# A change to a kernel

A Trainium2 kernel in raw Bass. Each change is traced through the code before it is run; then its result is given, and at the end why.

## The inputs

From the reference program:

~~~python
D_MODEL = 1024
BATCH = 1
SEQ = 1024
DEPTH = 1
DEC_BATCH = 1
DEC_SEQ = 256
PAST_LEN = 128
D_MIX = D_MODEL
HY_WIDTH = D_MIX // 2
HY_STREAMS = 3
SHORT_CONV = 3
FILT_BANDS = 16
FILT_EMB = 1 + 2 * FILT_BANDS
FILT_HIDDEN = 64
DECAY_TARGET = 1e-2
FAST_DECAY_PCT = 0.3
SLOW_DECAY_PCT = 1.5
N_HEADS = 8
QK_NOPE = 64
QK_ROPE = 32
QK_DIM = QK_NOPE + QK_ROPE
V_DIM = 64
MLA_WIDTH = N_HEADS * V_DIM
Q_LORA = 256
KV_LORA = 128
ROPE_THETA = 10000.0
Q_BLOCK = 128
D_FF = 4 * D_MODEL
PLE_DIM = 256
EPS = 1e-6
IN_COLS = HY_STREAMS * HY_WIDTH + Q_LORA + KV_LORA + QK_ROPE
kernel_name = "hymba_hyena_mla_encoder"
F32 = jnp.float32
~~~

The reference program's inputs, by name, type and shape:

~~~text
x_prompt: float32 [1, 1024, 1024]
x_sample: float32 [1, 256, 1024]
p_prompt: float32 [1, 1, 1024, 256]
p_sample: float32 [1, 1, 256, 256]
attn_norm_w: float32 [1, 1024]
w_in: float32 [1, 1024, 1952]
conv_w: float32 [1, 3, 1536]
conv_b: float32 [1, 1536]
filt_w1: float32 [1, 33, 64]
filt_b1: float32 [1, 64]
filt_freq: float32 [1, 64]
filt_w2: float32 [1, 64, 64]
filt_b2: float32 [1, 64]
filt_w3: float32 [1, 64, 1024]
filt_bias: float32 [1, 512]
q_a_norm_w: float32 [1, 256]
w_q_b: float32 [1, 256, 768]
kv_a_norm_w: float32 [1, 128]
w_kv_b: float32 [1, 128, 1024]
q_norm_w: float32 [1, 96]
k_norm_w: float32 [1, 96]
hy_out_norm_w: float32 [1, 512]
mla_out_norm_w: float32 [1, 512]
w_out: float32 [1, 1024, 1024]
mlp_norm_w: float32 [1, 1024]
w_mlp1: float32 [1, 1024, 4096]
w_mlp2: float32 [1, 4096, 1024]
w_ple_gate: float32 [1, 1024, 1024]
w_ple_proj: float32 [1, 256, 1024]
ple_norm_w: float32 [1, 1024]
~~~

## The kernel

This version passes the check below. Parts that the changes do not touch are left out, as marked.

~~~python
import math
from contextlib import ExitStack
import numpy as np
import concourse.bass as bass
from concourse import mybir
F32 = mybir.dt.float32
F32R = mybir.dt.float32r
ALU = mybir.AluOpType
ACT = mybir.ActivationFunctionType
AX = mybir.AxisListType
P = 128
D = 1024
LP, LS = 1024, 256
T = LP + LS
KD = D // P
HW = 512
CT = HW // P
NH, ROPE, QK = 8, 32, 96
EPS = 1e-6
BANK = 512
TOKENS = [(0, 512), (512, 512), (1024, 256)]
TZ = T + 1
SEG = [(0, 0, LP), (LP + 1, LP, LS)]
TURNS = 9
SAMPLE = 4
TILE = [0, 1, 2, 3, 8, 4, 5, 6, 7]
PAIR = [(0, 0), (0, 1), (1, 0), (1, 1), (2, 0), (3, 0), (3, 1), (4, 0), (4, 1)]
LAST = [1, 3, 4, 6, 8]
PAIR_COL = [0, 256, LP + 1, 512, 768]
STEP_OF = {(0, True): 0, (0, False): 1, (1, True): 2, (1, False): 3, (2, False): 4, (2, True): 5}
VALUE_TURN = {0: 0, 2: 1, 1: 2}
B_IN = 0
B_ATT = B_IN + 16
B_OUT = B_ATT + 7
B_MLP = B_OUT + 8
NPROD = 16 * 7 + 4 * 28
THREE = 12
B_PLE = B_MLP + NPROD
B_GATE = B_PLE + 2
B_END = B_GATE + 8
J_IN = 0
J_ATT = J_IN + 16
J_HY = J_ATT
J_MLA = J_HY + 8
J_MLP = J_MLA + 8
J_PLE = J_MLP + NPROD
J_GATE = J_PLE + 8
# ... lines 48 to 55 stand in the diff
          ("kr_norm", 1), ("filt_b1", 1), ("filt_freq", 1), ("filt_b2", 1), ("eps", 1)]
PCOL, _n = {}, 0
for _name, _w in PARAMS:
    PCOL[_name] = _n
    _n += _w
NPARAM = _n
TURN = float(np.nextafter(np.float32(2 * math.pi), np.float32(0)))
GROUPS = 10
ORDER = [1, 9, 0, 5, 3, 7, 2, 8, 4, 6]
YMAP = [2, 3, 18, 19, 8, 12, 0, 1, 10, 14, 4, 5, 11, 15, 6, 7, 9, 13, 16, 17]
class Steps:
    def __init__(self, eng, sem):
        self.eng, self.sem, self.start, self.count = eng, sem, 0, 0
    def did(self, ins):
        ins.then_inc(self.sem, 1)
        self.count += 1
    def settle(self, but=0):
        self.eng.wait_ge(self.sem, self.start + self.count - but)
    def link(self, ins):
        self.did(ins)
        self.settle()
    def enter(self, i, per):
        self.before, self.per = self.start + self.count, per
        self.start, self.count = i * per + self.before, 0
    def leave(self, times):
        assert self.count == self.per, (self.count, self.per)
        self.start, self.count = self.before + times * self.per, 0
def build(nc, A, OUT):
    with ExitStack() as ctx:
        def sem(name):
            return ctx.enter_context(nc.semaphore(name))
        SLAB = 212448
        ctx.enter_context(nc.sbuf_tensor("slab", [P, SLAB // 4], F32))
        BASE = 16512
        def at(name, cols, offset, dt=F32, parts=P):
            assert offset % 32 == 0 and offset + 4 * cols <= SLAB - 32, (name, offset + 4 * cols)
            return nc.alloc_sbuf_tensor_at(name, [parts, cols], dt, offset=BASE + offset)
        TB, GB = 4 * T, 4 * BANK
        PRM, LSUM, NMAX, CON, RING = 0, 384, 704, 736, 1760
        R1 = RING + 6 * 4096
        R2 = R1 + 16 * TB
        ZB = -(-CT * 4 * TZ // 32) * 32
        R3 = R2 + 2 * ZB
        R4 = R3 + 4 * TB
        prm = at("prm", NPARAM, PRM)
        lsum = at("lsum", 10 * NH, LSUM)
        nmax = at("nmax", 4, NMAX)
        con = at("con", 2 * P, CON)
        qms = at("qms", 20, R4 + 8 * TB + 224)
        mhalf = at("mhalf", 10, R4 + 8 * TB + 320)
        root = at("root", 20, R4 + 8 * TB)
        rinv = at("rinv", 20, R4 + 8 * TB + 96)
        gmax = at("gmax", 4, R4 + 8 * TB + 192)
# ... lines 109 to 241 left out
        ps = ctx.enter_context(nc.psum_tensor("ps", [P, 8 * BANK], F32))
# ... lines 243 to 245 left out
        def bank(k, n=BANK):
# ... lines 247 to 257 left out
        mm_done, acc_free = sem("mm_done"), sem("acc_free")
# ... lines 259 to 295 left out
        side_mm, side_free, res_ready = sem("side_mm"), sem("side_free"), sem("res_ready")
# ... lines 297 to 302 left out
        n_sq, n_sum, n_rt, n_hi, n_lo = [sem(n) for n in ("n_sq", "n_sum", "n_rt", "n_hi", "n_lo")]
# ... lines 304 to 314 left out
        def first_source(kk, c):
            tile, h = {B11: (T1, 0), B21: (B22, 0), T3: (T1, 1), T2: (T4, 0), T4: (T4, 1), T1: (T1, 1), B22: (B22, 1)}[c]
# ... lines 317 to 330 left out
        def product_done(i):
            return J_MLP + i + 1
# ... lines 333 to 381 left out
        def _(sp):
# ... lines 383 to 399 left out
            def load_key_scale(j):
                if j >= 3:
                    sp.wait_ge(c_f, 6 * j - 6)
                elif j == 1:
                    sp.wait_ge(acc_free, J_IN + 16)
# ... lines 405 to 472 left out
            sp.wait_ge(acc_free, J_IN + 10)
# ... lines 474 to 486 left out
            sp.wait_ge(acc_free, J_IN + 11)
# ... lines 488 to 494 left out
            sp.wait_ge(acc_free, J_IN + 12)
# ... lines 496 to 542 left out
            load_next(B_OUT, B_OUT % 2)
            load_next(B_OUT + 1, (B_OUT + 1) % 2)
            for k in range(3):
                sp.wait_ge(n_sq, k + 1)
                sp.wait_ge(n_lo, k + 1)
# ... lines 548 to 553 left out
            sp.wait_ge(n_lo, CT)
            sp.wait_ge(n_sq, CT)
            sp.dma_start(tok(X, 3), tok(A["xT"], 3)).then_inc(x_in[3], 16)
            load_next(B_OUT + 2, B_OUT % 2)
            load_next(B_OUT + 3, (B_OUT + 1) % 2)
# ... lines 559 to 568 left out
            for b in range(B_OUT + 4, B_OUT + 8):
                load_next(b, b % 2)
            def store_x(j):
                sp.wait_ge(acc_free, J_MLA + j + 1)
# ... lines 573 to 585 left out
            sp.wait_ge(w_lo, B_OUT + 7)
# ... lines 587 to 589 left out
            sp.wait_ge(w_lo, B_OUT + 8)
# ... lines 591 to 593 left out
            sp.wait_ge(mm_done, J_MLA + KD)
# ... lines 595 to 661 left out
            for c in range(1, 4):
                for kind, q in ((1, 3), (2, 4), (0, 5), (3, 6)):
                    sp.wait_ge(n_lo, operand_lo_done(4 * (7 * (c - 1) + q) + 3))
# ... lines 665 to 686 left out
        def _(act):
            fn = nc.scalar.activation
            def split(b, free=None):
                act.wait_ge(w_loaded[b % 2], 16 * ((b if b < B_MLP else b - NPROD) // 2 + 1))
                if free is not None:
                    act.wait_ge(*free)
                fn(wh[b % 2][:, :], wst[b % 2][:, :], ACT.Copy).then_inc(w_hi, 1)
# ... lines 694 to 713 left out
            def middle_tap(i):
                act.wait_ge(acc_free, J_IN + i + 1)
# ... lines 716 to 737 left out
            def split_at(i):
                split(B_IN + i, (mm_done, J_IN + i - 1))
            act.wait_ge(half_ready, 1)
            fn(gmax[:, 0:1], mhalf[:, 0:1], ACT.Sin)
            split(B_IN)
# ... lines 743 to 750 left out
            split(B_IN + 1)
# ... lines 752 to 783 left out
            act.wait_ge(acc_free, J_IN + 8)
            fn(hraw[:, 0:T], acc(J_IN + 8), ACT.Identity, scale=par("kv_a")).then_inc(acc_free, 1)
# ... lines 786 to 794 left out
            def query_latent(k):
# ... lines 796 to 803 left out
                act.wait_ge(acc_free, J_IN + 10 + k)
                fn(hraw[:, 0:T], acc(J_IN + 10 + k), ACT.Identity, scale=par("q_a", k)).then_inc(acc_free, 1)
# ... lines 806 to 950 left out
            for n in range(TURNS * NH):
# ... lines 952 to 978 left out
                if n == 66:
                    split(B_OUT, (v_mm, 12))
# ... lines 981 to 984 left out
            split(B_OUT + 1, (pq_mm, 24))
# ... lines 986 to 996 left out
            split(B_OUT + 2, (mm_done, J_HY + 2))
            act.wait_ge(turned, 4)
            fn(fact[:, :], bank(7, P)[0:80, :], ACT.Copy).then_inc(rows_ready, 1)
            split(B_OUT + 3, (mm_done, J_HY + 4))
            for k in range(CT):
                mixer_hi(k)
            split(B_OUT + 4, (mm_done, J_HY + 6))
            split(B_OUT + 5, (mm_done, J_HY + 8))
            def x_part(k):
                fn(xh[k], tok(X, k), ACT.Copy).then_inc(n_hi, 1)
            def scale_x(j):
                m, kk = MORD[j], j // 2
                act.wait_ge(acc_free, J_MLA + j + 1)
                name = combo[B22 if j % 2 else T1][kk]
# ... lines 1011 to 1025 left out
            def first_hi(kk, c):
                if c in (B11, B21):
                    act.wait_ge(x_scaled, 2 * kk + (1 if c == B11 else 3 if kk == 3 else 2))
                else:
                    act.wait_ge(t_add, added(kk, {T3: 0, T2: 1, T4: 3, T1: 3, B22: 3}[c]))
                if c in (T4, T1, B22):
                    act.wait_ge(n_lo, KD + COUNT[kk, {T4: T2, T1: B11, B22: B21}[c]])
                elif kk == 3:
                    act.wait_ge(mm_done, J_MLA + KD)
                fn(hi_of(combo[c][kk]), first_source(kk, c), ACT.Copy).then_inc(n_hi, 1)
            def weight_hi(i):
                if i < 2:
                    act.wait_ge(mm_done, J_MLA + 6)
                elif i < 4:
                    act.wait_ge(mm_done, J_MLA + 8)
                else:
                    act.wait_ge(mm_done, product_done(i - 4))
                if i < 112:
                    n, q = i // 7, i % 7
                    if q in (0, 2):
                        act.wait_ge(*w1_loaded(2 * n))
                    elif q == 4:
                        act.wait_ge(*w1_loaded(2 * n + 1))
                    else:
                        act.wait_ge(s_add, S_ADD + 4 * n + {3: 1, 1: 2, 5: 3, 6: 4}[q])
                    f1, f2 = wraw[2 * n % 3], wraw[(2 * n + 1) % 3]
                    src = [f1[:, 0:BANK], s2_, f1[:, BANK:1024], s3_, f2[:, BANK:1024], s1_, s4_][q]
                else:
                    c, q, p = (i - 112) // 28, (i - 112) % 28 // 4, i % 4
                    if q < 2:
                        act.wait_ge(*w2_loaded(c, p, False))
                    elif q == 4:
                        act.wait_ge(*w2_loaded(c, p, True))
                    else:
                        act.wait_ge(s_add, second_sum(c, {2: 4 + 2 * p, 3: p, 5: 12 + p, 6: 5 + 2 * p}[q]))
                    f1, f2 = w2a[p], w2b[p]
                    src = [f1[:, 0:BANK], f1[:, BANK:1024], w2tmp[p % 2], f1[:, 0:BANK], f2[:, BANK:1024],
                           f2[:, 0:BANK], f1[:, BANK:1024]][q]
                fn(ring[i % 4][0][:, :], src, ACT.Copy).then_inc(w_hi, 1)
            def first_product_out(n):
                act.wait_ge(mm_done, product_done(7 * n))
                if n >= 2:
                    act.wait_ge(h_out[n % 2], H_OUT + 64 * (n // 2))
                elif n:
                    act.wait_ge(n_sum, 6)
                fn(two(raw(parts[n % 2][0], 0)), slot(7 * n), ACT.Copy).then_inc(p1_read, 1)
            def hidden_square(n, at_, tile):
                act.wait_ge(h_v, 4 * n + at_)
                fn(raw(*tile), raw(*tile), ACT.Square).then_inc(h_hi, 1)
            def second_hi(j, kk):
                c, q = j // 7, j % 7
                if j >= 3:
                    act.wait_ge(mm_done, product_done(112 + 4 * (j - 3) + 3))
                else:
                    act.wait_ge(mm_done, product_done(105 + (3, 3, 5)[j]))
                a, b = hid[kk]
                if q in (0, 1, 6):
                    kind = {0: 0, 1: 2, 6: 3}[q]
                    act.wait_ge(h_in[kind], H_IN + 64 * (c + 1))
                else:
                    act.wait_ge(t_add, second_added(c, {3: 0, 2: 1, 4: 2, 5: 3}[q], kk))
# ... lines 1087 to 1120 stand in the diff
            weight_hi(5)
            square_late(6)
            for kk in range(1, 4):
                first_hi(kk, B22)
            weight_hi(6)
            square_late(7)
            for i in range(1, 112):
                n, q = i // 7, i % 7
                a, b = parts[n % 2]
                if q == 1 and n:
                    first_product_out(n)
                if i > 3:
                    weight_hi(i + 3)
                if i == 9:
                    side_root(0, D)
                if i == 10:
                    act.wait_ge(turned, 5)
                    fn(rrow[:, :], bank(6, P)[0:10, :], ACT.Copy).then_inc(rows_ready, 1)
                if i in (13, 14):
                    for at_, tile in enumerate(((parts[i - 13][1], 1), (parts[i - 13][0], 0), (parts[i - 13][1], 0),
                                                (parts[i - 13][0], 1))):
                        hidden_square(i - 13, at_ + 1, tile)
                if n > 1 and q == 3:
                    hidden_square(n, 1, (b, 1))
                if n > 1 and q == 5:
                    hidden_square(n, 2, (a, 0))
                if n > 1 and q == 6:
                    hidden_square(n, 3, (b, 0))
                if n > 2 and q == 0:
                    hidden_square(n - 1, 4, (parts[(n - 1) % 2][0], 1))
                if i in (109, 110):
                    for kk in range(2):
                        second_hi(0, 2 * (i - 109) + kk)
            for i in range(112):
                if i == 0:
                    hidden_square(15, 4, (parts[1][0], 1))
                if i + 3 < 112:
                    weight_hi(112 + i + 3)
                if i < 2:
                    for kk in range(2):
                        second_hi(1, 2 * i + kk)
                if i == 4:
                    for kk in range(4):
                        second_hi(2, kk)
                if 4 <= i < 104:
                    second_hi(i // 4 + 2, i % 4)
                if i == 106:
                    act.wait_ge(pst_in, 32)
                    act.wait_ge(n_lo, operand_lo_done(111))
                    act.wait_ge(ps_read, PS_READ + 112 + 92)
                    for k in range(2):
                        fn(xh[6 + k], pst[k][:, :], ACT.Copy).then_inc(h_hi, 1)
            split(B_PLE, (mm_done, product_done(222)))
            split(B_PLE + 1, (mm_done, product_done(223)))
            for m in range(KD):
# ... lines 1176 to 1182 left out
                act.wait_ge(acc_free, J_PLE - NPROD + m)
                fn(pp[m], acc(J_PLE + m + 1), ACT.Copy).then_inc(acc_free, 1)
                if m in (3, 7):
                    split(B_GATE + m // 4, (mm_done, J_PLE + m + 1))
# ... lines 1187 to 1190 left out
            for m in range(KD):
# ... lines 1192 to 1195 left out
                act.wait_ge(acc_free, j - NPROD)
# ... lines 1197 to 1200 left out
                if m < 7:
                    fn(dsq[:, :], acc(j + 1), ACT.Sigmoid).then_inc(acc_free, 1)
                else:
                    for c, (o, n) in enumerate(TOKENS):
                        act.wait_ge(mm_done, j + 1 + c)
                        fn(dsq[:, o:o + n], acc(j + 1)[:, o:o + n], ACT.Sigmoid).then_inc(acc_free, 1)
                if m < 6:
                    split(B_GATE + 2 + m, (mm_done, j + 1))
        @block.gpsimd
        def _(pool):
# ... lines 1211 to 1213 left out
            G.tensor_tensor(rxi[:, :], msx[:, :], mhalf[:, :], ALU.pow).then_inc(rxi_ready, 1)
            pool.wait_ge(kv_var, 1)
            G.tensor_tensor(kvf[:, :], kvv[:, :], mhalf[:, :], ALU.pow).then_inc(kvf_ready, 1)
            def operand_lo(j, i, key):
                o, n, _, _ = CHUNK[i]
                step = operand_step(j, i, key)
                pool.wait_ge(c_hi, step + 1)
                hi, lo = (kh, kl) if key else (qh, ql)
                G.tensor_tensor(lo[j % 2][:, o:o + n], cfc[step % 2][:, 0:n], hi[j % 2][:, o:o + n].bitcast(F32),
                                ALU.subtract).then_inc(c_lo, 1)
            def query_scale(j):
                pool.wait_ge(qs_ev, j + 1)
                if j == 0:
                    pool.wait_ge(half_ready, 1)
                if j >= 2:
                    pool.wait_ge(s_exp, TURNS * (j - 1))
                G.tensor_tensor(rinv[:, j % 2 * 10:j % 2 * 10 + 10], qms[:, j % 2 * 10:j % 2 * 10 + 10],
                                mhalf[:, :], ALU.pow).then_inc(rinv_ready, 1)
            for i in range(3):
                operand_lo(0, i, True)
            for i in range(3):
                operand_lo(0, i, False)
            query_scale(0)
            for j in range(1, NH):
                for i in range(2):
                    operand_lo(j, i, True)
                    operand_lo(j, i, False)
                operand_lo(j, 2, False)
                query_scale(j)
                operand_lo(j, 2, True)
            pool.wait_ge(norm_var, 1)
            G.tensor_tensor(hpow[:, :], hvar[:, :], mhalf[:, :], ALU.pow).then_inc(norm_pow, 1)
            pool.wait_ge(norm_var, 2)
            G.tensor_tensor(opow[:, :], ovar[:, :], mhalf[:, :], ALU.pow).then_inc(norm_pow, 1)
            def first_weights(n, late):
                f1, f2 = wraw[2 * n % 3], wraw[(2 * n + 1) % 3]
                a11, a12, a21, a22 = f1[:, 0:BANK], f1[:, BANK:1024], f2[:, 0:BANK], f2[:, BANK:1024]
                if not late:
                    pool.wait_ge(*w1_loaded(2 * n))
                    pool.wait_ge(*w1_loaded(2 * n + 1))
                    if n:
                        pool.wait_ge(w_lo, weight_lo(7 * n - 7 + 3))
                        pool.wait_ge(s_add, S_ADD + 4 * n)
                    else:
                        pool.wait_ge(x_in[6], 48)
                        pool.wait_ge(x_scaled, 6)
                    G.tensor_tensor(s3_, a11, a21, ALU.subtract).then_inc(s_add, 1)
                    pool.wait_ge(s_add, S_ADD + 4 * n + 1)
                    G.tensor_tensor(s2_, a22, s3_, ALU.subtract).then_inc(s_add, 1)
                else:
                    if n:
                        pool.wait_ge(w_lo, weight_lo(7 * n - 7 + 6))
# ... lines 1266 to 1271 stand in the diff
            first_weights(0, False)
            first_weights(0, True)
            for n in range(1, 16):
                first_weights(n, False)
                first_weights(n, True)
            def second_add(c, kind, kk):
                a, b = hid[kk]
                if kind == 0:
                    pool.wait_ge(h_in[1], H_IN + 64 * (c + 1))
                    pool.wait_ge(h_in[3], H_IN + 64 * (c + 1))
                    G.tensor_tensor(raw(a, 1), raw(b, 1), raw(a, 1), ALU.subtract).then_inc(t_add, 1)
                elif kind == 1:
                    pool.wait_ge(n_lo, operand_lo_done(28 * c + kk))
                    pool.wait_ge(t_add, second_added(c, 0, kk))
                    G.tensor_tensor(raw(a, 0), raw(a, 1), raw(a, 0), ALU.add).then_inc(t_add, 1)
                elif kind == 2:
                    pool.wait_ge(n_lo, operand_lo_done(28 * c + 4 + kk))
                    pool.wait_ge(t_add, second_added(c, 1, kk))
                    G.tensor_tensor(raw(b, 0), raw(b, 0), raw(a, 0), ALU.subtract).then_inc(t_add, 1)
                else:
                    pool.wait_ge(n_lo, operand_lo_done(28 * c + 8 + kk))
                    G.tensor_tensor(raw(a, 0), raw(b, 1), raw(a, 0), ALU.subtract).then_inc(t_add, 1)
            def second_weights(c, kind, p):
                f1, f2 = w2a[p], w2b[p]
                a11, a12, a21, a22 = f1[:, 0:BANK], f1[:, BANK:1024], f2[:, 0:BANK], f2[:, BANK:1024]
                at_ = 112 + 28 * c
                if kind == 3:
                    pool.wait_ge(*w2_loaded(c, p, True))
                    pool.wait_ge(w_lo, weight_lo(at_ + p))
                    G.tensor_tensor(a11, a11, a21, ALU.subtract).then_inc(s_add, 1)
                elif kind == 2:
                    if p >= 2:
                        pool.wait_ge(w_lo, weight_lo(at_ + 8 + p - 2))
                    elif c:
                        pool.wait_ge(w_lo, weight_lo(at_ - 28 + 8 + p + 2))
                    else:
                        pool.wait_ge(h_out[1], H_OUT + 64 * 8)
                    pool.wait_ge(s_add, second_sum(c, p))
                    G.tensor_tensor(w2tmp[p % 2], a22, a11, ALU.subtract).then_inc(s_add, 1)
                elif kind == 4:
                    pool.wait_ge(w_lo, weight_lo(at_ + 4 + p))
                    pool.wait_ge(s_add, second_sum(c, 4 + 2 * p))
                    G.tensor_tensor(a12, a12, w2tmp[p % 2], ALU.subtract).then_inc(s_add, 1)
                else:
                    pool.wait_ge(s_add, second_sum(c, p))
                    G.tensor_tensor(a21, a21, a22, ALU.add).then_inc(s_add, 1)
            for c in range(4):
                for kk in range(4):
                    second_add(c, 0, kk)
                for kk in range(4):
                    second_add(c, 1, kk)
                for p in range(4):
# ... lines 1324 to 1337 left out
        def _(dve):
            V = nc.vector
            st = Steps(dve, dve_step)
            def split(b, slot):
                dve.wait_ge(w_hi, b + 1)
                V.tensor_tensor(wl[slot][:, :], wst[slot][:, :], wh[slot][:, :].bitcast(F32),
                                ALU.subtract).then_inc(w_lo, 1)
# ... lines 1345 to 1386 left out
            def lows(i):
                if i >= 2:
                    split(B_IN + i, i % 2)
# ... lines 1390 to 1398 left out
            def normed(i):
# ... lines 1400 to 1402 left out
                if i == 12:
                    dve.wait_ge(acc_free, J_IN + 12)
                for c, o, n in SEG:
                    tt(hraw[:, 1 + c:1 + c + n], acc(J_IN + i)[:, o:o + n], rx[:, o:o + n], ALU.mult)
                tell(acc_free)
# ... lines 1408 to 1511 left out
            split(B_IN, 0)
# ... lines 1513 to 1517 left out
            split(B_IN + 1, 1)
# ... lines 1519 to 1590 left out
            dve.wait_ge(acc_free, J_IN + 9)
# ... lines 1592 to 1594 left out
            tell(acc_free)
# ... lines 1596 to 1879 left out
            def hyena_lo(k):
                dve.wait_ge(n_hi, k + 1)
                V.scalar_tensor_tensor(hyl[k], hyr[k][:, :], par("hy_norm", k), hyh[k][:, :].bitcast(F32),
                                       ALU.mult, ALU.subtract).then_inc(n_lo, 1)
# ... lines 1884 to 1900 left out
            for n in range(TURNS * NH):
# ... lines 1902 to 1932 left out
                if n == 67:
                    split(B_OUT, B_OUT % 2)
# ... lines 1935 to 1940 left out
            split(B_OUT + 1, (B_OUT + 1) % 2)
            dve.wait_ge(s_exp, TURNS * NH)
            dve.wait_ge(o_ev, 40)
            def mixer_lo(k):
# ... lines 1945 to 1949 left out
                ins.then_inc(n_lo, 1)
# ... lines 1951 to 1963 left out
            def hyena_residual(m):
# ... lines 1965 to 1968 left out
                V.tensor_tensor(prod[m % 2][:, :], acc(j), rhy[:, :], ALU.mult).then_inc(acc_free, 1)
                dve.wait_ge(acc_free, j + 1)
                dve.wait_ge(x_in[m], 32)
                V.tensor_tensor(tok(X, m), tok(X, m), prod[m % 2][:, :], ALU.add).then_inc(res_ready, 1)
            def mla_residual(q):
                j, m = J_MLA + q, MORD[q]
                dve.wait_ge(mm_done, j + 1)
                dve.wait_ge(res_ready, m + 1)
                V.tensor_tensor(tok(X, m), tok(X, m), acc(j), ALU.add).then_inc(acc_free, 1)
                dve.wait_ge(acc_free, j + 1)
# ... lines 1979 to 1982 left out
            split(B_OUT + 2, B_OUT % 2)
# ... lines 1984 to 1993 left out
            split(B_OUT + 3, (B_OUT + 1) % 2)
# ... lines 1995 to 2004 left out
            split(B_OUT + 4, B_OUT % 2)
            hyena_residual(6)
            hyena_residual(7)
            split(B_OUT + 5, (B_OUT + 1) % 2)
            def x_part(k):
                dve.wait_ge(n_hi, KD + 28 + 112 + k + 1)
                V.tensor_tensor(xl[k], tok(X, k), xh[k].bitcast(F32), ALU.subtract).then_inc(n_lo, 1)
# ... lines 2012 to 2015 left out
            def first_lo(kk, c):
                name = combo[c][kk]
                dve.wait_ge(n_hi, KD + COUNT[kk, c])
                V.tensor_tensor(lo_of(name), first_source(kk, c), hi_of(name).bitcast(F32), ALU.subtract).then_inc(n_lo, 1)
            def first_add(kk, c):
                b11, b12 = raw(combo[T1][kk], 0), raw(combo[T1][kk], 1)
                b21, b22 = raw(combo[B22][kk], 0), raw(combo[B22][kk], 1)
                t2, t4 = raw(combo[T4][kk], 0), raw(combo[T4][kk], 1)
                if c == T3:
# ... lines 2025 to 2028 left out
                elif c == T2:
                    name = combo[T4][kk]
# ... lines 2031 to 2034 left out
                elif c == T4:
                    dve.wait_ge(t_add, added(kk, 1))
                    V.tensor_tensor(t4, b21, t2, ALU.subtract).then_inc(t_add, 1)
                else:
                    dve.wait_ge(n_lo, KD + COUNT[kk, T3])
                    V.tensor_tensor(b12, b22, t2, ALU.subtract).then_inc(t_add, 1)
            def weight_low(i):
                if i < 112:
                    n, q = i // 7, i % 7
                    f1, f2 = wraw[2 * n % 3], wraw[(2 * n + 1) % 3]
                    src = [f1[:, 0:BANK], s2_, f1[:, BANK:1024], s3_, f2[:, BANK:1024], s1_, s4_][q]
                else:
                    q, p = (i - 112) % 28 // 4, i % 4
                    f1, f2 = w2a[p], w2b[p]
                    src = [f1[:, 0:BANK], f1[:, BANK:1024], w2tmp[p % 2], f1[:, 0:BANK], f2[:, BANK:1024],
                           f2[:, 0:BANK], f1[:, BANK:1024]][q]
                h, l = ring[i % 4]
                dve.wait_ge(w_hi, weight_lo(i))
                V.tensor_tensor(l[:, :], src, h[:, :].bitcast(F32), ALU.subtract).then_inc(w_lo, 1)
# ... lines 2054 to 2095 left out
            def second_lo(j, kk):
                q = j % 7
                a, b = hid[kk]
                dve.wait_ge(n_hi, operand_lo_done(4 * j + kk))
                src = [raw(a, 0), raw(b, 0), raw(a, 0), raw(a, 1), raw(b, 0), raw(a, 0), raw(b, 1)][q]
                name = buf[j % 3][kk]
                V.tensor_tensor(lo_of(name), src, hi_of(name).bitcast(F32), ALU.subtract).then_inc(n_lo, 1)
            def output_sum(i):
                c, q, p = i // 28, i % 28 // 4, i % 4
                base = PS_READ + 112
                dve.wait_ge(mm_done, product_done(112 + i))
                x11, x12 = tok(X, p)[:, 0:HALF], tok(X, p)[:, HALF:T]
                x21, x22 = tok(X, 4 + p)[:, 0:HALF], tok(X, 4 + p)[:, HALF:T]
                s16 = raw(*first_sum[p])
                if i >= 4:
                    dve.wait_ge(ps_read, base + i - 3)
                if c == 0 and i == 0:
                    dve.wait_ge(n_lo, operand_lo_done(0))
                if c == 0 and q in (1, 3, 5):
                    for g in {1: (0,), 3: (2, 3), 5: (1,)}[q]:
                        dve.wait_ge(x_in[g], 48 + 64 + (16 if g == MORD[6] else 0))
                def add(x):
                    return V.tensor_tensor(two(x), two(x), slot(112 + i), ALU.add)
                if q == 0:
                    if c:
                        add(s16)
                    else:
                        V.tensor_copy(two(s16), slot(112 + i)).then_inc(ps_read, 1)
                        return
                    add(x11).then_inc(ps_read, 1)
                elif q == 3:
                    add(x22)
                    add(x21).then_inc(ps_read, 1)
                elif q == 5:
                    add(x22)
                    add(x12).then_inc(ps_read, 1)
                else:
                    add({1: x11, 2: s16, 4: x21, 6: x12}[q]).then_inc(ps_read, 1)
                if c == 3 and q in (2, 4, 5) or c == 0 and q == 1:
                    dve.wait_ge(ps_read, base + i + 1)
                    x = {1: x11, 2: x12, 4: x21, 5: x22}[q]
                    st.link(V.tensor_tensor(x, x, s16, ALU.add))
            def held_hidden(n):
                a, b = parts[n]
                dve.wait_ge(r_in, R_IN + 16)
                for tile, h in (((b, 1), 0), ((a, 0), 0), ((b, 0), 1), ((a, 1), 1)):
                    hidden_part(tile, h)
            def late_square(j):
                add_square(j, (n_sq, 8 + j + 1), raw(late_x[j - 5][0]))
            for j in range(KD):
                mla_residual(j)
                if j == 2:
                    add_square(1, (n_sq, 8 + 2))
                if j in (4, 5):
# ... lines 2150 to 2175 stand in the diff
            product_out(1)
# ... lines 2177 to 2185 stand in the diff
            first_lo(2, T1)
            first_lo(3, T1)
            product_out(3)
            weight_low(6)
            for kk in range(1, 4):
                first_lo(kk, B22)
            product_out(4)
            weight_low(7)
            late_square(6)
            for i in range(5, 112):
                if i > 5:
                    product_out(i - 1)
                weight_low(i + 3)
                if i == 6:
                    late_square(7)
                if i == 10:
                    dve.wait_ge(n_rt, 1)
                    V.reciprocal(rinv[:, 0:10], root[:, 0:10]).then_inc(diag_ready, 1)
                if i == 13:
                    held_hidden(0)
                if i == 14:
                    held_hidden(1)
                if i in (109, 110):
                    for kk in range(2):
                        second_lo(0, 2 * (i - 109) + kk)
            product_out(111)
            for i in range(112):
                if i:
                    output_sum(i - 1)
                if i + 3 < 112:
                    weight_low(112 + i + 3)
                if i < 2:
                    for kk in range(2):
                        second_lo(1, 2 * i + kk)
                if i == 4:
                    for kk in range(4):
                        second_lo(2, kk)
                if 4 <= i < 104:
                    second_lo(i // 4 + 2, i % 4)
                if i == 106:
                    for k in range(2):
                        dve.wait_ge(h_hi, 64 + k + 1)
                        V.tensor_tensor(xl[6 + k], pst[k][:, :], xh[6 + k].bitcast(F32), ALU.subtract
                                        ).then_inc(h_lo, 1)
            output_sum(111)
            dve.wait_ge(mm_done, product_done(222))
            split(B_PLE, B_PLE % 2)
            dve.wait_ge(mm_done, product_done(223))
            split(B_PLE + 1, (B_PLE + 1) % 2)
            dve.wait_ge(h_lo, 2)
            for m in range(KD):
                if m:
                    add_square(KD - 1 + m, (pp_sq, m + 1))
                if m in (3, 7):
                    split(B_GATE + m // 4, (B_GATE + m // 4) % 2)
# ... lines 2241 to 2247 left out
            for m in range(KD):
# ... lines 2249 to 2252 left out
                for c, (o, n) in enumerate(TOKENS if m == 7 else [(0, T)]):
                    dve.wait_ge(acc_free, J_GATE - NPROD + m + 1 + c)
# ... lines 2255 to 2257 left out
                if m < 6:
                    split(B_GATE + 2 + m, (B_GATE + m) % 2)
        @block.tensor
        def _(pe):
# ... lines 2262 to 2271 left out
            def slot_ready(j):
                if j >= 2:
                    pe.wait_ge(acc_free, (j if j < J_PLE else j - NPROD) - 1)
# ... lines 2275 to 2393 left out
            def key_tokens(t):
                if t == 0:
                    pe.wait_ge(wk_lo, 1)
                    pe.wait_ge(lk_in, 32)
                    pe.wait_ge(acc_free, J_IN + 14)
# ... lines 2399 to 2414 left out
            def key_scale_turn():
                pe.wait_ge(kinvt_ready, 1)
                pe.wait_ge(acc_free, J_IN + 15)
# ... lines 2418 to 2575 left out
            def scores(n):
# ... lines 2577 to 2579 left out
                else:
                    pe.wait_ge(acc_free, J_ATT - 1 + n)
# ... lines 2582 to 2662 left out
                    ins = mm(bank(6)[:, t:t + 1], sub(dss, t), ones[:, 0:1], start=True, stop=True)
                if 9 in tiles:
                    ins.then_inc(side_mm, 1)
            def r_turn():
                pe.wait_ge(diag_ready, 2)
                nc.tensor.transpose(bank(6, P)[0:10, :], rinv[:, 0:10], ident).then_inc(turned, 1)
            def side_spread(q, part):
                pe.wait_ge(diag_ready, 2 + q)
                if part:
                    pe.wait_ge(side_free, 1)
                    ins = mm(bank(6, LS), ones, drc[:, 2 * BANK:T], start=True, stop=True)
                else:
                    for n in range(2):
                        ins = mm(bank(6 + n), ones, drc[:, n * BANK:(n + 1) * BANK], start=True, stop=True)
                ins.then_inc(side_mm, 1)
            def asides(q, *at):
                steps = [lambda: side_sums(q), lambda: side_spread(q, 0), lambda: side_spread(q, 1)]
                return {k: [f] for k, f in zip(at, steps) if k is not None}
            def half_out(j, b, m, operands, waits=(), aside={}):
                weights_ready(b)
                linear(j, j, b % 2, range(4 * (m % 2), 4 * (m % 2) + 4), operands, waits, aside=aside)
            hy_x = [(hyh[k][:, :], hyl[k]) for k in range(CT)]
            hs = list(zip(HH, HL))
            pe.wait_ge(s_exp, TURNS * NH)
            half_out(J_HY, B_OUT, 0, hy_x, [(n_lo, k + 1) for k in range(CT)],
                     {1: [lambda: values(39)], 2: [lambda: output_sums(0, 0)], 3: [lambda: output_sums(0, 1)]})
            half_out(J_HY + 1, B_OUT, 1, hy_x, aside={k: [lambda k=k: output_sums(1 if k < 2 else 3, k % 2)] for k in range(4)})
            half_out(J_HY + 2, B_OUT + 1, 2, hy_x, aside={k: [lambda k=k: output_sums(2, k)] for k in range(2)})
            half_out(J_HY + 3, B_OUT + 1, 3, hy_x, aside={0: [output_factor_turn]})
            for m in range(4, KD):
                half_out(J_HY + m, B_OUT + m // 2, m, hy_x)
            for m in range(KD):
                half_out(J_MLA + m, B_OUT + 4 + m // 2, m, hs, [(n_lo, CT + k + 1) for k in range(CT)] if m == 0 else ())
            x2 = list(zip(xh, xl))
            def product(i, xs, waits=()):
                pe.wait_ge(w_lo, weight_lo(i))
                h, l = ring[i % 4]
                out = slot(i)
                for kk in range(4):
                    if waits:
                        pe.wait_ge(*waits[kk])
                    w = slice(kk * P, (kk + 1) * P)
                    for a, b in ((h, hi_of), (h, lo_of), (l, hi_of)):
                        for c in range(2):
                            ins = mm(out[:, c, :], a[:, w], two(b(xs[kk]))[:, c, :],
                                     start=kk == 0 and a is h and b is hi_of, stop=kk == 3 and a is l)
                ins.then_inc(mm_done, 1)
            for i in range(112):
                n, q = i // 7, i % 7
                u = i - 3 if i < THREE else i - 4
                if i == THREE:
                    pe.wait_ge(rows_ready, 5)
                elif u >= 0 and u % 7 == 0:
                    pe.wait_ge(p1_read, P1_READ + u // 7 + 1)
                elif u >= 0:
                    pe.wait_ge(ps_read, PS_READ + u // 7 * 7 + (0, 1, 2, 3, 4, 6, 7)[u % 7])
                product(i, combo[q], [(n_lo, KD + COUNT[kk, q]) for kk in range(4)] if n == 0 else ())
                if i == 0:
                    pe.wait_ge(acc_free, J_MLP)
                if i in (8, 9):
                    side_sums(0, range(5 * (i - 8), 5 * (i - 8) + 5))
                if i == 10:
                    r_turn()
            for i in range(112):
                j = i // 4
                if i < 4:
                    pe.wait_ge(ps_read, PS_READ + 105 + (3, 4, 6, 7)[i])
                else:
                    pe.wait_ge(ps_read, PS_READ + 112 + i - 3)
                product(112 + i, buf[j % 3], [(n_lo, operand_lo_done(4 * j + kk)) for kk in range(4)])
            for m in range(KD):
                if m % 4 == 0:
                    weights_ready(B_PLE + m // 4)
                if m < 2:
                    pe.wait_ge(ps_read, PS_READ + 112 + 110 + 2 * m)
                linear(J_PLE + m, J_PLE + m + 1, (B_PLE + m // 4) % 2, (2 * (m % 4), 2 * (m % 4) + 1),
                       x2[6:8], [(h_lo, 1), (h_lo, 2)])
            for m in range(2):
                weights_ready(B_GATE + m)
                linear(J_GATE + m, J_GATE + m + 1, (B_GATE + m) % 2, range(KD), x2,
                       [(n_lo, KD + 28 + 112 + 1 + k) for k in range(KD)] if m == 0 else (),
                       aside=asides(1, None, None, 0) if m else asides(1, 3, 6))
            for m in range(2, 6):
                weights_ready(B_GATE + m)
                linear(J_GATE + m, J_GATE + m + 1, (B_GATE + m) % 2, range(KD), x2)
            weights_ready(B_GATE + 6)
            linear(J_GATE + 6, J_GATE + 7, B_GATE % 2, range(KD), x2)
            weights_ready(B_GATE + 7)
            slot_ready(J_GATE + 7)
            last = (B_GATE + 7) % 2
            for o, n in TOKENS:
                ins = passes(acc(J_GATE + 8)[:, o:o + n],
                             [((sub(wh[last], k), sub(wl[last], k)), (x2[k][0][:, o:o + n], x2[k][1][:, o:o + n]))
                              for k in range(KD)])
                ins.then_inc(mm_done, 1)
def fft_tables():
    out = np.zeros((GROUPS, P, 1024))
    b = np.arange(P)[:, None]
    for g in range(GROUPS):
        n, R = (512, 4) if g in (1, 9) else (2048, 16)
        two = 2.0 / n
        if g >= 2:
            r = 1 if g == 9 else g - 1
            th = 2 * np.pi * b * (R * np.arange(P)[None, :] + r) / n
            c, s = np.cos(th), np.sin(th)
            out[g, :, 0:512] = np.concatenate([c, -s, -s, -c], 1)
            out[g, :, 512:] = two * np.concatenate([c.T, s.T, -s.T, c.T], 1)
        else:
            h = np.arange(64)[None, :]
            t0, t1 = 2 * np.pi * b * R * h / n, 2 * np.pi * b * (R * h + R // 2) / n
            m = [np.zeros((P, P)) for _ in range(4)]
            m[0][:, :64], m[1][:, 64:] = np.cos(t0), np.cos(t1)
# ... lines 2775 to 2821 left out
def weight_blocks(w_in, w_q_b, w_kv_b, w_out, w_ple_gate, w_ple_proj):
    wb = np.zeros((B_END - NPROD, 8, P, P), np.float32)
    kr = w_in[:, 1920:1952]
    both = np.concatenate([kr, kr[:, SWAP]], 1)
# ... lines 2826 to 2841 left out
    wb[B_OUT:B_OUT + 8] = np.stack([halves[0], halves[1][MORD]]).reshape(8, 8, P, P)
# ... lines 2843 to 2916 left out
~~~

## The check

Each version is built for the chip and then run in the instruction-level simulator with its race detector on. The run must end, and the outputs must be finite and agree with the reference within bounds. A version can fail by a data race, a semaphore race, a deadlock, NaN or inf, wrong values, a read of memory that it has not written, or a refusal by the build. The simulator fills memory that was never written with NaN and refuses most reads of bytes that still belong to an earlier tile. The race detector takes semaphore waits and drains, with what follows from them, as order. Queue order serves between TensorE's matmuls and transposes, except in the row-tile case below; on another engine it does not order a compute instruction's write after an earlier compute instruction's read, whatever the distance. It also counts as data races, when nothing orders them, two engines on one PSUM bank and 32-partition quadrant, reads included; two matmuls from different row tiles of one tiling mode into one bank and quadrant; and two Pool instructions in which different Q7 cores both read or both write the same 16 partitions, the cores being counted from each operand's start partition. A wait on an engine's compute instruction covers its earlier compute instructions. Most reads of SBUF or PSUM bytes last written under another tensor's name are refused, padding included.

## Change 1, to the kernel above

~~~diff
--- before.py
+++ after.py
@@ -48,8 +48,8 @@
 MORD = [0, 4, 1, 5, 2, 6, 3, 7]
 B11, T2, B21, T3, T4, T1, B22 = range(7)
 LOWS = [(), [(0, B11), (0, B21)], [(0, T3), (0, T2)], [(1, B11), (1, B21), (0, T4)], [(1, T3), (1, T2), (0, T1)],
-        [(2, B11), (2, B21), (1, T4)], [(2, T3), (2, T2), (3, B11)],
-        [(0, B22), (3, T2), (3, B21), (2, T4), (3, T3), (3, T4), (1, T1), (2, T1), (3, T1), (1, B22), (2, B22), (3, B22)]]
+        [(2, B11), (2, B21), (1, T4)], [(2, T3), (2, T2), (0, B22)],
+        [(3, B11), (3, T2), (3, B21), (2, T4), (3, T3), (3, T4), (1, T1), (2, T1), (3, T1), (1, B22), (2, B22), (3, B22)]]
 COUNT = {kc: n + 1 for n, kc in enumerate(sum((list(t) for t in LOWS), []))}
 PARAMS = [("attn_norm", 8), ("mlp_norm", 8), ("ple_norm", 8), ("hy_norm", 4), ("mla_norm", 4),
           ("q_a", 2), ("kv_a", 1), ("conv", 48), ("filt_bias", 4), ("q_norm", 1), ("k_norm", 1),
@@ -1087,34 +1087,36 @@
                 src = [raw(a, 0), raw(b, 0), raw(a, 0), raw(a, 1), raw(b, 0), raw(a, 0), raw(b, 1)][q]
                 fn(hi_of(buf[j % 3][kk]), src, ACT.Copy).then_inc(n_hi, 1)
             for j in range(KD):
+                if j in (1, 3):
+                    split(B_OUT + 6 + j // 2, (mm_done, J_MLA + j + 1))
+                if j == 6:
+                    first_hi(2, T3)
+                    first_hi(2, T2)
                 if j == 7:
-                    weight_hi(1)
+                    first_hi(3, B11)
                     weight_hi(2)
                 scale_x(j)
-                if j == 6:
+                if j < 6:
+                    for kk, c in LOWS[j]:
+                        first_hi(kk, c)
+                if j == 5:
                     weight_hi(0)
-                if j < 7:
-                    for kk, c in LOWS[j]:
-                        if kk < 3:
-                            first_hi(kk, c)
                 if j < 3:
                     square_x(j)
                 elif 4 <= j < 6:
                     square_x(j - 1)
-                if j in (1, 3):
-                    split(B_OUT + 6 + j // 2, (mm_done, J_MLA + j + 1))
                 if j == 6:
-                    first_hi(3, B11)
                     first_hi(0, B22)
-            weight_hi(3)
+                    weight_hi(1)
             first_hi(3, T2)
             first_hi(3, B21)
-            first_product_out(0)
+            weight_hi(3)
             first_hi(2, T4)
             first_hi(3, T3)
+            first_product_out(0)
             weight_hi(4)
+            first_hi(3, T4)
             square_late(5)
-            first_hi(3, T4)
             first_hi(1, T1)
             first_hi(2, T1)
             first_hi(3, T1)
@@ -1266,6 +1268,7 @@
                     else:
                         pool.wait_ge(x_in[7], 48)
                         pool.wait_ge(x_scaled, 9)
+                        pool.wait_ge(n_lo, KD + COUNT[3, B21])
                     G.tensor_tensor(s1_, a21, a22, ALU.add).then_inc(s_add, 1)
                     pool.wait_ge(s_add, S_ADD + 4 * n + 2)
                     G.tensor_tensor(s4_, a12, s2_, ALU.subtract).then_inc(s_add, 1)
@@ -2150,26 +2153,28 @@
                     add_square(j - 2, (n_sq, 8 + j - 1))
                 if j in (1, 3):
                     split(B_OUT + 6 + j // 2, (B_OUT + j // 2) % 2)
-                if j == 6:
-                    weight_low(0)
                 if j == 7:
-                    weight_low(1)
+                    first_lo(3, B11)
                 if j % 2:
                     first_add(j // 2, T3)
                     first_add(j // 2, T2)
-                if j < 7:
+                if j < 6:
                     for kk, c in LOWS[j]:
-                        if kk < 3:
-                            first_lo(kk, c)
+                        first_lo(kk, c)
+                if j == 5:
+                    weight_low(0)
+                if j == 6:
+                    first_lo(2, T3)
+                    first_lo(2, T2)
                 if j and j % 2 == 0:
                     first_add(j // 2 - 1, T4)
                     first_add(j // 2 - 1, T1)
                 if j == 6:
-                    first_lo(3, B11)
                     first_lo(0, B22)
+                    weight_low(1)
+            weight_low(2)
             first_lo(3, T2)
             first_lo(3, B21)
-            weight_low(2)
             first_lo(2, T4)
             first_lo(3, T3)
             weight_low(3)
@@ -2177,9 +2182,9 @@
             first_add(3, T4)
             first_add(3, T1)
             weight_low(4)
+            first_lo(3, T4)
             add_square(4, (n_sq, 8 + 5))
             late_square(5)
-            first_lo(3, T4)
             product_out(2)
             weight_low(5)
             first_lo(1, T1)
~~~

### Trace

1. Hunks in order.
 - `LOWS`: rows 6 and 7 swap (3,B11) with (0,B22), so `COUNT` changes for both.
 - ACT: splits of B_OUT+6 and +7 move before `scale_x(1)` and `scale_x(3)`. (2,T3) and (2,T2) move before `scale_x(6)`, and (3,B11) moves to j=7. `weight_hi(0)` moves to j=5, `weight_hi(1)` to j=6. `weight_hi(3)`, `first_product_out(0)` and (3,T4) shift.
 - Pool: one added wait on `n_lo` before `s1_`.
 - DVE: `weight_low(0)` moves to j=5, `weight_low(1)` to j=6, `first_lo(3,B11)` to j=7, `weight_low(2)` before (3,T2). (3,T4) moves before the squares.

2. The new `COUNT` by hand.
 - Rows 1 to 5 give 13 entries: B11/B21 of 0 = 1,2; T3/T2 of 0 = 3,4; (1,B11) 5, (1,B21) 6, (0,T4) 7; (1,T3) 8, (1,T2) 9, (0,T1) 10; (2,B11) 11, (2,B21) 12, (1,T4) 13.
 - Row 6: (2,T3) 14, (2,T2) 15, (0,B22) 16.
 - Row 7: (3,B11) 17, (3,T2) 18, (3,B21) 19, (2,T4) 20, (3,T3) 21, (3,T4) 22, (1,T1) 23, (2,T1) 24, (3,T1) 25, then B22 of 1,2,3 = 26 to 28.

3. Does ACT raise `n_hi` in that order? The loop emits 13 through j=5. At j=6 it emits (2,T3), (2,T2), then (0,B22) after `scale_x(6)`: 14,15,16. j=7 emits (3,B11): 17. After it come (3,T2), (3,B21), (2,T4), (3,T3), (3,T4), (1,T1), (2,T1), (3,T1), then the three B22. All twelve places agree.

4. Does DVE raise `n_lo` alike? j=6: (2,T3) 14, (2,T2) 15, (0,B22) 16. j=7: (3,B11) 17. Then 18, 19, 20, 21, then (3,T4) at 22 after `weight_low(4)`, then (1,T1) 23. It agrees, so every `KD + COUNT` wait names its own event.

5. Weight order. `w_hi` on ACT: splits at j=1 and 3, then weights 0 (j=5), 1 (j=6), 2 (j=7), 3, 4, 5. DVE: splits at 1 and 3, then 0 (j=5), 1 (j=6), 2, 3, 4, 5. Same sequence.

6. Do the moved splits block? ACT at j=1 waits `(mm_done, J_MLA + 2)`, which `scale_x(1)` also implies through `acc_free`, since DVE's residual waits `mm_done` first. DVE splits after residual 1. Nothing in residual 1 needs ACT's later work, and the same holds at j=3.

7. Ring writes come earlier. `weight_hi(0)` formerly followed `scale_x(6)`, hence `mm_done` at J_MLA+7. It now rests on its own `mm_done, J_MLA + 6`. Outputs 4 and 5 use B_OUT+6 = 29, slot 1; outputs 6 and 7 use B_OUT+7 = 30, slot 0. Is ring[0] or ring[1] in slot 0? The definition of `ring` is left out. The split of the waits (i<2 at +6, i<4 at +8) matches one slot being free at +6, so each threshold fits its slot. The low writes follow through `w_hi`.

8. Raw operand hazards. `first_hi` of T4/T1/B22 waits on the low of T2/B11/B21, consistent with the high part overwriting raw half 0. (0,B22) needs n_lo 2, long met. (2,T4) needs 15, (3,T4) needs 18, (3,T1) needs 17: all earlier on DVE. `first_add(2, T1)` overwrites b12, the source of T3, and waits `COUNT[2, T3]` = 14; DVE emits that just before at j=6. `first_add(3, T1)` waits 21, and `first_lo(3, T3)` precedes it.

9. (2,T3) before `scale_x(6)`: the source is guarded by `t_add, added(2, 0)`, set by DVE at j=5. The destination has no further wait for kk=2. That DVE add follows residual 5, so every hyena matmul and six MLA outputs are complete. The placement of `combo[T3][2]` is unprinted; no printed access between residuals 5 and 6 is shown to hold it. For kk=3, (3,B11) keeps `mm_done, J_MLA + KD`.

10. Is that last wait reachable? Output 7 needs `acc_free` J_MLA+6, given by residual 5, and w_lo of B_OUT+7, given at j=3. It needs neither residual 6 nor 7. So ACT at j=7 proceeds, and `x_scaled` 7 for (3,B11) comes from `scale_x(6)`.

11. Cycle question on DVE: `weight_low(0)` now stands before residual 6 and `weight_low(1)` before residual 7. `weight_hi(0)` needs `w1_loaded(0)`. `weight_hi(1)` needs s_add 2, hence Pool's `w1_loaded(0)`, `w1_loaded(1)`, `x_in[6]` 48 and `x_scaled` 6. `x_scaled` 6 comes from `scale_x(5)`. `MORD[5]` is 6, so its store needs residual 5 only. The printed SP waits here are w_lo B_OUT+7 (j=1), w_lo B_OUT+8 (j=3) and `mm_done, J_MLA + KD` (step 10): all reachable. Whether a store of j=6 or 7 stands before those loads is in left-out lines, and that stays open.

12. Pool's new wait, n_lo KD+19: DVE reaches (3,B21) after `weight_low(2)`, which needs only `w1_loaded(0)` and matmuls. ACT's (3,T2), (3,B21) and `weight_hi(3)` (s_add 1) do not need `s1_`. On ACT the first user of s_add 3 is `weight_hi(5)`, later in its order. No cycle forms.

13. Tail. `first_product_out(0)` needs product 0: w_lo of weight 0, lows 1,5,11,17, all before DVE's `product_out(1)`. Product 1 needs T2 lows 4,9,15,18 and weight 1. Product 0 also puts `acc_free, J_MLP` before product 1, met by residual 7. DVE's `product_out(1)` therefore ends even if it waits for `p1_read`, since ACT reaches that through (3,T3), whose `t_add` was set at j=7. ACT's (3,T4) then waits for `first_add(3, T1)`, shortly after `product_out(1)`. `weight_hi(4)` needs product 0 and `w1_loaded(1)`.

14. Squares: `add_square(4)` needs n_sq 13, from ACT's `square_x(4)` at j=5. `late_square(5)` follows ACT's `square_late(5)`, now after (3,T4) on both engines. The orders match.

15. Weighing: values are unchanged, since only order moves and every count matches. The riskiest new access is the early write of ring[0], closed by `act.wait_ge(mm_done, J_MLA + 6)`. The largest remaining danger is a deadlock through SP's unseen order of stores and weight loads. Printed lines give no failure, so the forecast is a pass.

Verdict before the run: it passes the check (chance of passing: 79 in 100).

### Result

The version failed with a data race.

~~~text
PsumBankConflict: PSUM bank conflict (core 0): PE WRITE(ps) and the earlier DVE READ(ps) both use PSUM bank 0, partitions 0-31, and nothing orders them: the earlier instruction is DVE instruction #893 and engine PE is only synchronized with DVE instructions through #892.
Prior Instruction I-6262 : DVE TensorTensor wait:S[res_ready]>=4 out=[dt.float32@X_165_set+3840:[[10240, 128], [1, 1280]]] in=[dt.float32@X_165_set+3840:[[10240, 128], [1, 1280]], dt.float32@ps_set:[[4096, 128], [1, 1280]]] op=AluOpType.add  update:S[acc_free]++1
Current Instruction I-12762 :  PE Matmult wait:S[n_lo]>=9 out=[dt.float32@ps_set:[[4096, 128], [1, 320]]] in=[dt.float32r@rU0_168_set:[[1280, 128], [1, 320]], dt.float32r@ringh1_240_set:[[512, 128], [1, 128]]] start_tensor_calc=True stop_tensor_calc=False tile_size=(128, 128) tile_position=(0, 0) 
~~~

## Trying a fix

The message sets a PE matmul, waiting `n_lo` >= 9 = KD + COUNT[0, B11], against a DVE add that waits `res_ready` >= 4. The matmul opens `product(0)`. The add writes X at 3840 = 3 * 1280, so m = 3 and, as MORD[6] is 3, it is `mla_residual(6)`, whose `ps` input covers bank 0. Before output 7, `slot_ready` likely waits only for residual 5. `product(0)` adds weight 0's `w_lo`, which used to follow residual 6. The change moved `weight_low(0)` to the end of j=5, directly before that residual: #892 against #893. The `acc_free, J_MLP` wait comes only after `product(0)`. PE must wait for residual 6's own count, J_MLA + 7 = J_MLP - 1, before `product(0)`. Moving `weight_low(0)` back would undo the change. The later products already stand behind J_MLP.

~~~diff
--- before.py
+++ after.py
@@ -2716,4 +2716,6 @@
                 n, q = i // 7, i % 7
                 u = i - 3 if i < THREE else i - 4
+                if i == 0:
+                    pe.wait_ge(acc_free, J_MLP - 1)
                 if i == THREE:
                     pe.wait_ge(rows_ready, 5)
~~~

Residual 6 raises `acc_free` to J_MLP - 1, so bank 0 is read before `product(0)` writes it. The wait adds no cycle: residual 6 needs output 6, which PE issued earlier, and DVE work that does not need product 0. No count or space changes. What remains is the early (2,T3) and (2,T2) destinations, the ring and the unseen SP order, which this race may have hidden. A pass is likely. Chance of passing: 84 in 100.

The patched version passed the check.

The run confirms that `acc_free` at J_MLP - 1 orders product 0 after residual 6, and shows no race or deadlock behind it; the patched version was not run on a chip. The patch cures the fault and keeps every move of the change. It gives up only a start of product 0 before residual 6 ends. The reading of `slot_ready` for output 7 rests on left-out lines.

## Why change 1 failed

Two engines that touch one PSUM bank and quadrant need an order that comes from a wait or a drain; the check applies this rule, reads included. For i = 0, u is -3, so none of the three slot waits applies. Until the change, `pe.wait_ge(w_lo, weight_lo(0))` covered the read as well, because DVE raised that count after `mla_residual(6)`.

A chip could be harmed (not run). If the weight arrives late, `weight_low(0)` releases PE and residual 6 together. The Trainium skill's PSUM page says that a TensorE write and a VectorE read on one bank and quadrant at once raise an error, and that the reads return wrong data.

The trace in hindsight. Step 13 stopped short. It noted that product 0 "puts `acc_free, J_MLP` before product 1, met by residual 7", but never asked what orders product 0's own write after residual 6. Step 11 had already recorded that "`weight_low(0)` now stands before residual 6", and used it only to look for a cycle. Step 7 followed the moved weight into the ring buffers and not into PSUM. Step 15 then called the early write of ring[0] the riskiest new access and said that the printed lines give no failure.

The assumption was that a w_lo wait still carried everything it had carried before. The wait for (3,B11), n_lo 25, does follow residual 7, but it stands only before kk = 3. The kk = 0 matmul has already written the bank by then.

Step 12 is also loose. DVE reaches `weight_low(2)` only after `weight_low(1)`, which needs s_add 2. That adds no cycle, since Pool's new wait comes later.

To carry over. When a change moves a semaphore-raising instruction earlier on its engine, list the accesses it used to follow. For each consumer of that semaphore, find what still orders its own accesses after those that they conflict with, in SBUF or by PSUM bank and quadrant, before the first of them.
